# FFN down projection: the last right-hand sums of the seven-product scheme moved from the Vector engine to GpSimd, between the layer-norm gain and shift rows

A Trainium2 kernel in raw Bass, reviewed for correctness before it was run.

## The reference

~~~python
import math
import jax, jax.numpy as jnp
from jax import lax
import numpy as np
D_MODEL = 1024
BATCH = 1
SEQ = 1024
DEPTH = 1
DEC_BATCH = 8
DEC_SEQ = 8
PAST_LEN = 1024
PAGE_SIZE = 128
HEAD_DIM = 64
NSA_HEADS = 8
NSA_KV_HEADS = 2
NSA_GROUP = NSA_HEADS // NSA_KV_HEADS
CMP_BLOCK = 32
CMP_STRIDE = 16
CMP_HIDDEN = 2 * HEAD_DIM
SEL_BLOCK = 64
N_SELECT = 16
WINDOW = 512
FOX_HEADS = 8
N_BUCKETS = 32
MAX_DISTANCE = 128
D_FF = 2816
CONV_W = 3
PLE_DIM = 256
Q_BLOCK = 128
ALPHA = (2.0 * DEPTH) ** 0.25
BETA = (8.0 * DEPTH) ** -0.25
LN_EPS = 1e-5
NSA_Q_W = NSA_HEADS * HEAD_DIM
NSA_KV_W = NSA_KV_HEADS * HEAD_DIM
NSA_GATE_W = NSA_HEADS * 3
FOX_W = FOX_HEADS * HEAD_DIM
IN_SPLITS = (NSA_Q_W, 6 * NSA_KV_W, NSA_GATE_W, FOX_W, FOX_W, FOX_W, FOX_HEADS, D_MODEL, D_MODEL)
D_IN = sum(IN_SPLITS)
kernel_name = "hybrid_nsa_fox_decoder_step"
def layer_norm(x, g, b):
    xf = x.astype(jnp.float32)
    mu = jnp.mean(xf, axis=-1, keepdims=True)
    var = jnp.mean(jnp.square(xf - mu), axis=-1, keepdims=True)
    y = (xf - mu) * lax.rsqrt(var + LN_EPS) * g.astype(jnp.float32) + b.astype(jnp.float32)
    return y.astype(x.dtype)
def masked_softmax(logits, mask):
    l = jnp.where(mask, logits.astype(jnp.float32), -jnp.inf)
    m = jnp.max(l, axis=-1, keepdims=True)
    m = jnp.where(jnp.isfinite(m), m, 0.0)
    e = jnp.where(mask, jnp.exp(l - m), 0.0)
    return e / jnp.maximum(jnp.sum(e, axis=-1, keepdims=True), 1e-30)
def t5_bucket(dist):
    n = jnp.maximum(dist, 0)
    max_exact = N_BUCKETS // 2
    nf = jnp.maximum(n, 1).astype(jnp.float32)
    large = max_exact + (jnp.log(nf / max_exact) / math.log(MAX_DISTANCE / max_exact)
                         * (N_BUCKETS - max_exact)).astype(jnp.int32)
    large = jnp.minimum(large, N_BUCKETS - 1)
    return jnp.where(n < max_exact, n, large)
def to_blocks(a):
    B, T = a.shape[:2]
    return jnp.swapaxes(a.reshape((B, T // Q_BLOCK, Q_BLOCK) + a.shape[2:]), 0, 1)
def from_blocks(a):
    a = jnp.swapaxes(a, 0, 1)
    return a.reshape((a.shape[0], a.shape[1] * a.shape[2]) + a.shape[3:])
def gather_pages(cache, page_table):
    g = cache[page_table]
    return g.reshape((g.shape[0], g.shape[1] * g.shape[2]) + g.shape[3:])
def project(h, w_in, b_forget):
    B, T, _ = h.shape
    z = h @ w_in
    idx = np.cumsum(IN_SPLITS)[:-1].tolist()
    nq, nkv, ng, fq, fk, fv, ff, ga, gb = jnp.split(z, idx, axis=-1)
    nq = nq.reshape(B, T, NSA_KV_HEADS, NSA_GROUP, HEAD_DIM)
    nkv = nkv.reshape(B, T, 6, NSA_KV_HEADS, HEAD_DIM)
    ng = jax.nn.sigmoid(ng.reshape(B, T, NSA_KV_HEADS, NSA_GROUP, 3))
    fq = fq.reshape(B, T, FOX_HEADS, HEAD_DIM)
    fk = fk.reshape(B, T, FOX_HEADS, HEAD_DIM)
    fv = fv.reshape(B, T, FOX_HEADS, HEAD_DIM)
    logf = jax.nn.log_sigmoid((ff + b_forget).astype(jnp.float32))
    return nq, nkv, ng, fq, fk, fv, logf, ga, gb
def compress(raw, pe, w1, w2):
    T = raw.shape[1]
    n_c = (T - CMP_BLOCK) // CMP_STRIDE + 1
    idx = np.arange(n_c)[:, None] * CMP_STRIDE + np.arange(CMP_BLOCK)[None, :]
    blocks = raw[:, idx] + pe[None, None, :, None, :]
    hid = jax.nn.gelu(jnp.einsum('bnlhd,ldk->bnhk', blocks, w1))
    return jnp.einsum('bnhk,kd->bnhd', hid, w2), jnp.asarray(idx[:, -1], dtype=jnp.int32)
def sel_blocks(raw):
    B, T = raw.shape[:2]
    n_sel = -(-T // SEL_BLOCK)
    raw = jnp.pad(raw, ((0, 0), (0, n_sel * SEL_BLOCK - T), (0, 0), (0, 0)))
    return raw.reshape(B, n_sel, SEL_BLOCK, NSA_KV_HEADS, HEAD_DIM)
def nsa_prepare(rows, W):
    kc, cpos = compress(rows[:, :, 0], W['nsa_cmp_pe'][0], W['nsa_cmp_w1'][0], W['nsa_cmp_w2'][0])
    vc, _ = compress(rows[:, :, 1], W['nsa_cmp_pe'][1], W['nsa_cmp_w1'][1], W['nsa_cmp_w2'][1])
    ks = sel_blocks(rows[:, :, 2])
    vs = sel_blocks(rows[:, :, 3])
    n_c, n_sel = kc.shape[1], ks.shape[1]
    start = np.arange(n_c)[:, None] * CMP_STRIDE
    j = np.arange(n_sel)[None, :]
    ov = jnp.asarray((start < (j + 1) * SEL_BLOCK) & (start + CMP_BLOCK > j * SEL_BLOCK), dtype=jnp.float32)
    return kc, vc, cpos, ks, vs, ov
def nsa_block(q, qpos, g, kc, vc, cpos, ks, vs, ov, kw, vw, wpos, tb):
    B, Tq = q.shape[:2]
    scale = HEAD_DIM ** -0.5
    dc = qpos[:, None] - cpos[None, :]
    lc = jnp.einsum('bthgd,bnhd->bhgtn', q, kc).astype(jnp.float32) * scale
    lc = lc + jnp.transpose(tb[t5_bucket(dc)], (2, 3, 0, 1))
    pc = masked_softmax(lc, dc >= 0)
    oc = jnp.einsum('bhgtn,bnhd->bthgd', pc.astype(vc.dtype), vc)
    n_sel = ks.shape[1]
    imp = jnp.einsum('bhgtn,nj->bhtj', pc, ov)
    blk = jnp.arange(n_sel, dtype=jnp.int32)[None, :]
    qblk = (qpos // SEL_BLOCK)[:, None]
    forced = (blk == 0) | (blk == qblk) | (blk == qblk - 1)
    imp = jnp.where(forced, jnp.inf, jnp.where(blk > qblk, -jnp.inf, imp))
    top_s, top_i = lax.top_k(imp, min(N_SELECT, n_sel))
    valid = top_s > -jnp.inf
    bi = jnp.arange(B)[:, None, None, None]
    hi = jnp.arange(NSA_KV_HEADS)[None, :, None, None]
    kg = jnp.transpose(ks, (0, 3, 1, 2, 4))[bi, hi, top_i]
    vg = jnp.transpose(vs, (0, 3, 1, 2, 4))[bi, hi, top_i]
    kpos = top_i[..., None] * SEL_BLOCK + jnp.arange(SEL_BLOCK, dtype=jnp.int32)
    ds = qpos[None, None, :, None, None] - kpos
    bias_s = jax.vmap(lambda tbh, bk: tbh[bk], in_axes=(1, 1), out_axes=1)(tb, t5_bucket(ds))
    ls = jnp.einsum('bthgd,bhtnsd->bhgtns', q, kg).astype(jnp.float32) * scale + jnp.moveaxis(bias_s, -1, 2)
    n_k = top_i.shape[-1] * SEL_BLOCK
    ms = (valid[..., None] & (ds >= 0)).reshape(B, NSA_KV_HEADS, 1, Tq, n_k)
    ps = masked_softmax(ls.reshape(B, NSA_KV_HEADS, NSA_GROUP, Tq, n_k), ms)
    osl = jnp.einsum('bhgtm,bhtmd->bthgd', ps.astype(vs.dtype), vg.reshape(B, NSA_KV_HEADS, Tq, n_k, HEAD_DIM))
    dw = qpos[:, None] - wpos[None, :]
    lw = jnp.einsum('bthgd,bshd->bhgts', q, kw).astype(jnp.float32) * scale
    lw = lw + jnp.transpose(tb[t5_bucket(dw)], (2, 3, 0, 1))
    pw = masked_softmax(lw, (dw >= 0) & (dw < WINDOW) & (wpos[None, :] >= 0))
    ow = jnp.einsum('bhgts,bshd->bthgd', pw.astype(vw.dtype), vw)
    return g[..., 0:1] * oc + g[..., 1:2] * osl + g[..., 2:3] * ow
def fox_block(q, qpos, cq, k, v, ck, kpos):
    scale = HEAD_DIM ** -0.5
    l = jnp.einsum('bthd,bshd->bhts', q, k).astype(jnp.float32) * scale
    l = l + jnp.transpose(cq, (0, 2, 1))[..., None] - jnp.transpose(ck, (0, 2, 1))[:, :, None, :]
    p = masked_softmax(l, kpos[None, :] <= qpos[:, None])
    return jnp.einsum('bhts,bshd->bthd', p.astype(v.dtype), v)
def merge(o_nsa, o_fox, ga, gb, W):
    B, T = o_nsa.shape[:2]
    a = o_nsa.reshape(B, T, NSA_Q_W) @ W['w_branch_a']
    b = o_fox.reshape(B, T, FOX_W) @ W['w_branch_b']
    return (jax.nn.sigmoid(ga) * a + jax.nn.sigmoid(gb) * b) @ W['w_out']
def finish_layer(x, mix, p_emb, conv_prev, W):
    x = layer_norm(ALPHA * x + mix, W['ln1_g'], W['ln1_b'])
    T = x.shape[1]
    u = x @ W['w_ffn_up']
    ext = jnp.concatenate([conv_prev.astype(u.dtype), u], axis=1)
    conv = W['ffn_conv_b'] + sum(W['ffn_conv_w'][k] * ext[:, k:k + T] for k in range(CONV_W))
    f = (jax.nn.gelu(conv) * (x @ W['w_ffn_gate'])) @ W['w_ffn_down']
    x = layer_norm(ALPHA * x + f, W['ln2_g'], W['ln2_b'])
    x = x + jax.nn.sigmoid(x @ W['w_ple_gate']) * (p_emb @ W['w_ple'])
    return x, ext[:, T:]
def prompt_layer(x, p_emb, W, tb):
    B, T = x.shape[:2]
    nq, nkv, ng, fq, fk, fv, logf, ga, gb = project(x, W['w_in'], W['b_forget'])
    kc, vc, cpos, ks, vs, ov = nsa_prepare(nkv[:, :, :4], W)
    kw_pad = jnp.pad(nkv[:, :, 4:], ((0, 0), (WINDOW, 0), (0, 0), (0, 0), (0, 0)))
    c = jnp.cumsum(logf, axis=1)
    kpos = jnp.arange(T, dtype=jnp.int32)
    def block(args):
        i, q_b, g_b, fq_b, c_b = args
        t0 = i * Q_BLOCK
        qpos = t0 + jnp.arange(Q_BLOCK, dtype=jnp.int32)
        kw_b = lax.dynamic_slice_in_dim(kw_pad, t0, WINDOW + Q_BLOCK, axis=1)
        wpos = t0 - WINDOW + jnp.arange(WINDOW + Q_BLOCK, dtype=jnp.int32)
        o_n = nsa_block(q_b, qpos, g_b, kc, vc, cpos, ks, vs, ov, kw_b[:, :, 0], kw_b[:, :, 1], wpos, tb)
        o_f = fox_block(fq_b, qpos, c_b, fk, fv, c, kpos)
        return o_n, o_f
    nb = T // Q_BLOCK
    o_n, o_f = lax.map(block, (jnp.arange(nb, dtype=jnp.int32), to_blocks(nq), to_blocks(ng),
                                to_blocks(fq), to_blocks(c)))
    mix = merge(from_blocks(o_n), from_blocks(o_f), ga, gb, W)
    y, conv_state = finish_layer(x, mix, p_emb, jnp.zeros((B, CONV_W - 1, D_FF), x.dtype), W)
    wb = min(WINDOW, T)
    return y, (jnp.stack([fk, fv], axis=2), logf, nkv[:, :, :4], nkv[:, T - wb:, 4:], conv_state)
def sample_layer(x, p_emb, c_fox_kv, c_fox_logf, c_nsa, win, conv_prev, page_table, W, tb):
    S = x.shape[1]
    nq, nkv, ng, fq, fk, fv, logf, ga, gb = project(x, W['w_in'], W['b_forget'])
    past_nsa = gather_pages(c_nsa, page_table)
    P = past_nsa.shape[1]
    qpos = P + jnp.arange(S, dtype=jnp.int32)
    kc, vc, cpos, ks, vs, ov = nsa_prepare(jnp.concatenate([past_nsa, nkv[:, :, :4]], axis=1), W)
    wb = win.shape[1]
    win_all = jnp.concatenate([win, nkv[:, :, 4:]], axis=1)
    wpos = P - wb + jnp.arange(wb + S, dtype=jnp.int32)
    o_n = nsa_block(nq, qpos, ng, kc, vc, cpos, ks, vs, ov, win_all[:, :, 0], win_all[:, :, 1], wpos, tb)
    past_fox = gather_pages(c_fox_kv, page_table)
    k_all = jnp.concatenate([past_fox[:, :, 0], fk], axis=1)
    v_all = jnp.concatenate([past_fox[:, :, 1], fv], axis=1)
    logf_all = jnp.concatenate([gather_pages(c_fox_logf, page_table).astype(jnp.float32), logf], axis=1)
    c = jnp.cumsum(logf_all, axis=1)
    o_f = fox_block(fq, qpos, c[:, P:], k_all, v_all, c, jnp.arange(P + S, dtype=jnp.int32))
    mix = merge(o_n, o_f, ga, gb, W)
    y, conv_state = finish_layer(x, mix, p_emb, conv_prev, W)
    return y, (jnp.stack([fk, fv], axis=2), logf, nkv[:, :, :4], win_all[:, S:], conv_state)
def setup_inputs(seed: int = 0) -> dict:
    key = jax.random.key(seed)
    ks = jax.random.split(key, 40)
    n_pages = PAST_LEN // PAGE_SIZE
    n_pool = (5 * DEC_BATCH * n_pages) // 4
    wb = min(WINDOW, PAST_LEN)
    def nrm(k, shape, s=1.0):
        return s * jax.random.normal(k, shape, jnp.float32)
    page_table = jax.random.permutation(ks[9], n_pool)[: DEC_BATCH * n_pages].reshape(DEC_BATCH, n_pages).astype(jnp.int32)
    return {
        "x_prompt": nrm(ks[0], (BATCH, SEQ, D_MODEL)),
        "x_sample": nrm(ks[1], (DEC_BATCH, DEC_SEQ, D_MODEL)),
        "p_prompt": nrm(ks[2], (DEPTH, BATCH, SEQ, PLE_DIM)),
        "p_sample": nrm(ks[3], (DEPTH, DEC_BATCH, DEC_SEQ, PLE_DIM)),
        "cache_fox_kv": nrm(ks[4], (DEPTH, n_pool, PAGE_SIZE, 2, FOX_HEADS, HEAD_DIM)),
        "cache_fox_logf": jax.nn.log_sigmoid(4.0 + nrm(ks[5], (DEPTH, n_pool, PAGE_SIZE, FOX_HEADS))),
        "cache_nsa_kv": nrm(ks[6], (DEPTH, n_pool, PAGE_SIZE, 4, NSA_KV_HEADS, HEAD_DIM)),
        "state_nsa_win": nrm(ks[7], (DEPTH, DEC_BATCH, wb, 2, NSA_KV_HEADS, HEAD_DIM)),
        "state_ffn_conv": nrm(ks[8], (DEPTH, DEC_BATCH, CONV_W - 1, D_FF)),
        "page_table": page_table,
        "w_in": nrm(ks[10], (DEPTH, D_MODEL, D_IN), D_MODEL ** -0.5),
        "b_forget": 4.0 + nrm(ks[11], (DEPTH, FOX_HEADS), 0.5),
        "nsa_cmp_pe": nrm(ks[12], (DEPTH, 2, CMP_BLOCK, HEAD_DIM), 0.1),
        "nsa_cmp_w1": nrm(ks[13], (DEPTH, 2, CMP_BLOCK, HEAD_DIM, CMP_HIDDEN), (CMP_BLOCK * HEAD_DIM) ** -0.5),
        "nsa_cmp_w2": nrm(ks[14], (DEPTH, 2, CMP_HIDDEN, HEAD_DIM), CMP_HIDDEN ** -0.5),
        "rel_bias": nrm(ks[15], (N_BUCKETS, NSA_HEADS), 0.5),
        "w_branch_a": nrm(ks[16], (DEPTH, NSA_Q_W, D_MODEL), NSA_Q_W ** -0.5),
        "w_branch_b": nrm(ks[17], (DEPTH, FOX_W, D_MODEL), FOX_W ** -0.5),
        "w_out": nrm(ks[18], (DEPTH, D_MODEL, D_MODEL), BETA * D_MODEL ** -0.5),
        "ln1_g": 1.0 + nrm(ks[19], (DEPTH, D_MODEL), 0.05),
        "ln1_b": nrm(ks[20], (DEPTH, D_MODEL), 0.02),
        "ln2_g": 1.0 + nrm(ks[21], (DEPTH, D_MODEL), 0.05),
        "ln2_b": nrm(ks[22], (DEPTH, D_MODEL), 0.02),
        "w_ffn_up": nrm(ks[23], (DEPTH, D_MODEL, D_FF), D_MODEL ** -0.5),
        "w_ffn_gate": nrm(ks[24], (DEPTH, D_MODEL, D_FF), D_MODEL ** -0.5),
        "ffn_conv_w": nrm(ks[25], (DEPTH, CONV_W, D_FF), CONV_W ** -0.5),
        "ffn_conv_b": nrm(ks[26], (DEPTH, D_FF), 0.02),
        "w_ffn_down": nrm(ks[27], (DEPTH, D_FF, D_MODEL), BETA * D_FF ** -0.5),
        "w_ple": nrm(ks[28], (DEPTH, PLE_DIM, D_MODEL), PLE_DIM ** -0.5),
        "w_ple_gate": nrm(ks[29], (DEPTH, D_MODEL, D_MODEL), D_MODEL ** -0.5),
    }
def reference(x_prompt, x_sample, p_prompt, p_sample, cache_fox_kv, cache_fox_logf, cache_nsa_kv,
              state_nsa_win, state_ffn_conv, page_table, w_in, b_forget, nsa_cmp_pe, nsa_cmp_w1,
              nsa_cmp_w2, rel_bias, w_branch_a, w_branch_b, w_out, ln1_g, ln1_b, ln2_g, ln2_b,
              w_ffn_up, w_ffn_gate, ffn_conv_w, ffn_conv_b, w_ffn_down, w_ple, w_ple_gate):
    tb = rel_bias.reshape(N_BUCKETS, NSA_KV_HEADS, NSA_GROUP)
    xp, xs = x_prompt, x_sample
    st_p, st_s = [], []
    for i in range(DEPTH):
        W = {
            'w_in': w_in[i], 'b_forget': b_forget[i], 'nsa_cmp_pe': nsa_cmp_pe[i],
            'nsa_cmp_w1': nsa_cmp_w1[i], 'nsa_cmp_w2': nsa_cmp_w2[i], 'w_branch_a': w_branch_a[i],
            'w_branch_b': w_branch_b[i], 'w_out': w_out[i], 'ln1_g': ln1_g[i], 'ln1_b': ln1_b[i],
            'ln2_g': ln2_g[i], 'ln2_b': ln2_b[i], 'w_ffn_up': w_ffn_up[i], 'w_ffn_gate': w_ffn_gate[i],
            'ffn_conv_w': ffn_conv_w[i], 'ffn_conv_b': ffn_conv_b[i], 'w_ffn_down': w_ffn_down[i],
            'w_ple': w_ple[i], 'w_ple_gate': w_ple_gate[i],
        }
        xp, sp = prompt_layer(xp, p_prompt[i], W, tb)
        xs, ss = sample_layer(xs, p_sample[i], cache_fox_kv[i], cache_fox_logf[i], cache_nsa_kv[i],
                              state_nsa_win[i], state_ffn_conv[i], page_table, W, tb)
        st_p.append(sp)
        st_s.append(ss)
    def stk(lst, j):
        return jnp.stack([s[j] for s in lst])
    return (xp, xs, stk(st_p, 0), stk(st_s, 0), stk(st_p, 1), stk(st_s, 1), stk(st_p, 2), stk(st_s, 2),
            stk(st_p, 3), stk(st_s, 3), stk(st_p, 4), stk(st_s, 4))
_drawn_inputs = setup_inputs
def setup_inputs(seed=0):
    import zlib
    import numpy as np
    out = dict(_drawn_inputs(seed))
    spreads = {}
    factors = {'cache_fox_logf': 8.0,
     'cache_nsa_kv': 3.882,
     'nsa_cmp_pe': 7.068,
     'rel_bias': 4.936,
     'ln1_b': 2.818,
     'ln2_b': 3.15,
     'ffn_conv_b': 8.0}
    for name, (base, spread) in spreads.items():
        noise = np.random.default_rng([zlib.crc32(name.encode()), seed]).standard_normal(out[name].shape)
        drawn = base * np.exp(spread * noise) if base else spread * noise
        out[name] = __import__('jax').numpy.asarray(drawn.astype(out[name].dtype))
    for name, factor in factors.items():
        out[name] = (out[name] * factor).astype(out[name].dtype)
    return out
~~~

## The kernel before

This version passed the check below.

Parts that the change does not touch are left out, as marked.

~~~python
from contextlib import ExitStack
import concourse.bass as bass
from concourse import mybir
F32 = mybir.dt.float32
I32 = mybir.dt.int32
ALU = mybir.AluOpType
ACT = mybir.ActivationFunctionType
P = 128
D = 1024
KD = D // P
T = 1024
NREQ, TQ = 8, 8
PAST = 1024
PAGE = 128
NPAGE = PAST // PAGE
R = T + NREQ * TQ
NT = (R + P - 1) // P
RP = NT * P
NTP = T // P
HD = 64
NG, NKVH = 4, 2
FW = 512
CMP_N = (T - 32) // 16 + 1
WINDOW = 512
SEL = 64
DFF = 2816
NFF = DFF // P
PLE = 256
ALPHA = 2.0 ** 0.25
EPS = 1e-5
SCALE = HD ** -0.5
NEG = -1.0e30
FLOOR = 1.0e29
TINY = 1e-30
C_NQ, C_KV, C_FQ, C_FK = 0, 512, 1304, 1816
C_GA, C_GB = 2848, 3872
W_N = 1824
DIST0 = PAST + TQ - 1
NDIST = 1160
BLOCKS = ((0, 363), (363, 363), (726, R - 726))
HALF, PIECE = R // 2, R // 4
QUERY_BLOCKS, QUERY_N = 4, R // 4
CMP, SLC, WIN, FOX = 0, 1, 2, 3
def split(w, n=512):
    return [(s, min(n, w - s)) for s in range(0, w, n)]
class Core:
    def __init__(self, nc, dram, ctx):
        self.nc, self.dram, self.ctx, self.live = nc, dram, ctx, []
        self.ps = ctx.enter_context(nc.psum_tensor("ps", [P, 8, 512], F32))
        self.bank = self.ps[:].rearrange("p b n -> p (b n)")
    def sems(self, *names):
        new = [self.nc.alloc_semaphore(name=n) for n in names]
# ... lines 53 to 57 left out
    def scratch(self, name, shape):
        return self.nc.dram_tensor(name, shape, F32, kind="Internal").ap()
# ... lines 60 to 105 left out
PIECES = ((0, 512), (512, 800), (800, 1312), (1312, W_N))
# ... lines 107 to 113 left out
def project_rows(k, keep, io):
# ... lines 115 to 133 left out
    def rows_sync(sp):
        def load(i):
            t0, m = tiles[i]
            sp.dma_start(x_rows[0:m, i % 2, :], io["x_all"][t0:t0 + m, :]).then_inc(x_in[i % 2], 16)
        def forget_pages(some):
            for b, p in some:
                page = sp.value_load(keep.page_ids[0:1, b * NPAGE + p:b * NPAGE + p + 1], min_val=0, max_val=cache_pages - 1)
# ... lines 141 to 278 left out
COMPRESSOR_DMAS = 6
# ... lines 280 to 296 left out
def prepare_prompt(k, keep, io, rows):
    nc, ps, bank = k.nc, k.ps, k.bank
    rows_sync, rows_tensor, rows_scalar, rows_vector, rows_gpsimd = rows
    LOW, HIGH = 0, 7
    with ExitStack() as local:
# ... lines 302 to 448 left out
        def _(dve):
# ... lines 450 to 487 left out
            step(nc.vector.tensor_scalar(z[:], z[:], 0.0, None, ALU.min))
            nc.vector.tensor_tensor(logf[:], z[:], w[:], ALU.subtract).then_inc(logf_done, 1)
            save(0)
            dve.wait_ge(logfT_done, 2)
            dve.wait_ge(table_set, 2)
            nc.vector.tensor_tensor_scan(neg_c[:], one[0:8].broadcast_to([8, T]), logfT[:, 0:T], 0.0, ALU.mult,
                                         ALU.subtract).then_inc(sums_done, 1)
            dve.wait_ge(cw_in, 16 * COMPRESSOR_DMAS)
            for l in range(16):
# ... lines 497 to 516 left out
            nc.vector.tensor_tensor_scan(past[:, 0:PAST + TQ], one[0:NREQ * 8].broadcast_to([NREQ * 8, PAST + TQ]), past[:, 0:PAST + TQ], 0.0,
                                         ALU.mult, ALU.subtract).then_inc(past_set, 1)
            dve.wait_ge(past_set, 1)
            nc.vector.tensor_copy(past[:, PAST + TQ:].rearrange("p (b t) -> p b t", t=TQ),
# ... lines 521 to 546 left out
TILE_ORDER = (6, 0, 5, 1, 4, 2, 3, 7)
FIRST_TILE, LAST_TILE = TILE_ORDER[0], TILE_ORDER[-1]
ORDER = ((CMP, 0), (SLC, 0), (SLC, 1), (WIN, 0), (CMP, 1), (WIN, 1), (FOX, 0), (FOX, 1))
GROUPS, BIG = (SLC, CMP, WIN, FOX), (SLC, WIN, FOX)
PAIRS = [Pair((t * NTP + y) * 8 + x, t, i, br, j)
         for t in range(2) for y, i in enumerate(TILE_ORDER) for x, (br, j) in enumerate(ORDER)]
NPAIR, AHEAD, VALUES_BEHIND = len(PAIRS), 3, 2
TURNED_BEFORE = [sum(len(q.chunks) for q in PAIRS[:n]) for n in range(NPAIR + 1)]
FOX_SPLITS = [sum(q.branch == FOX and q.i > 0 for q in PAIRS[:n]) for n in range(NPAIR + 1)]
TURN_BANKS = (4, 5, 7)
# ... lines 557 to 872 left out
TILES = [(i * P, min(P, R - i * P)) for i in range(NT)]
LAST = NT - 1
NJ = NFF // 2
DOWN = (1, 6, 2, 5, 3, 7, 4)
STREAM = ([(1, j, "B11") for j in range(NJ)] + [(6, j, b) for j in range(NJ) for b in ("B12", "B11", "B22")] +
          [(2, j, "B21") for j in range(NJ)] + [(5, j, b) for j in range(NJ) for b in ("B12", "B11")] + [(3, j, "B22") for j in range(NJ)])
RING = 16
UNIT_BANKS = (6, 0, 2)
UNITS = [(i, n) for i in [*range(NT - 2), LAST, LAST - 1] for n in range(2)]
TAIL = 2 + 2 * NREQ
OUT_ORDER = (0, 4, 1, 5, 2, 6, 3, 7, 8)
OUT_TILES = [TILES[i] for i in OUT_ORDER]
NPAIRS_F = NFF // 2
UP, GATE = 0, 1
STEPS = [(0, UP, 0), (0, GATE, 0), (0, UP, 1), (0, GATE, 1)] + [(n, side, q) for n in range(1, NPAIRS_F) for side in (UP, GATE) for q in range(2)]
NSTEP = len(STEPS)
PRODUCTS = (1, 6, 7, 5, 2, 4, 3)
BANK_OF = {1: 0, 2: 0, 6: 1, 5: 2, 3: 2, 7: 3, 4: 3}
DVE_STEPS = 5
A_SIDE, B_SIDE, GA_SIDE, GB_SIDE = range(4)
NPAIRS_M = KD // 2
M_STEPS = [(q, n, side) for q in range(2) for n in range(NPAIRS_M) for side in range(4)]
NSTEP_M = len(M_STEPS)
# ... lines 896 to 902 left out
def factors(slot, kk, values, sums, q):
# ... lines 904 to 907 left out
    return {1: (a11, values[:, 0:h, low]), 6: (s2, t2), 7: (a21, values[:, 0:h, high]), 5: (s1, t1),
            2: (a12, values[:, h:kk, low]), 4: (a22, t4), 3: (s4, values[:, h:kk, high])}
def down_steps(z, j):
    return sum(NJ + 4 if y in (7, 4) else NJ + 3 for y in DOWN[:DOWN.index(z)]) + (j + 1 if j < NJ - 1 else NJ + 4 if z in (7, 4) else NJ + 3)
def down_banks(z, i):
# ... lines 913 to 983 left out
ARENA = 33416
NPAIR_R = NREQ // 2
HALVES = NPAGE // 2
# ... lines 987 to 1024 left out
class Ring:
    BANKS = (0, 1, 2)
# ... lines 1027 to 1114 left out
def left_sums(nc, pool, slot, kk, done, before):
    (a11, a12, a21, a22), (s1, s2, s4) = quarters(slot, kk)
    nc.gpsimd.tensor_tensor(s1, a21, a22, ALU.add).then_inc(done, 1)
    pool.wait_ge(done, before + 1)
    nc.gpsimd.tensor_tensor(s2, s1, a11, ALU.subtract).then_inc(done, 1)
    nc.gpsimd.tensor_tensor(a21, a11, a21, ALU.subtract).then_inc(done, 1)
    pool.wait_ge(done, before + 2)
    nc.gpsimd.tensor_tensor(s4, a12, s2, ALU.subtract).then_inc(done, 1)
def first_right_sums(nc, dve, values, kk, sums, q, done, before):
    low, high = pieces(q)
    t1, t2 = sums[0], sums[1]
    nc.vector.tensor_tensor(t1, values[:, 0:kk // 2, high], values[:, 0:kk // 2, low], ALU.subtract).then_inc(done, 1)
    dve.wait_ge(done, before + 1)
    nc.vector.tensor_tensor(t2, values[:, kk // 2:kk, high], t1, ALU.subtract).then_inc(done, 1)
def last_right_sums(nc, dve, values, kk, sums, q, done, before):
    low, high = pieces(q)
    b12 = values[:, 0:kk // 2, high]
    nc.vector.tensor_tensor(b12, values[:, kk // 2:kk, high], b12, ALU.subtract).then_inc(done, 1)
    dve.wait_ge(done, before + 2)
    nc.vector.tensor_tensor(sums[2], values[:, kk // 2:kk, low], sums[1], ALU.subtract).then_inc(done, 1)
def weights_there(n, side):
    return (32 if side == A_SIDE else 16) * (n + 1)
def request_attention(k, keep, io, arena, x_back, m_there):
    nc, ps, bank = k.nc, k.ps, k.bank
    F0, F1, S0, S1, W = 3, 4, 5, 6, 7
    CMP_AT, SLC_NEW, WIN_NEW, IMP_AT, SAME_AT = 0, 64, 128, 0, 32
    N_ = NPAIR_R
# ... lines 1142 to 1157 left out
    CONSTS, BIASES = 5, 32
    CMP_C, SLC_C, WIN_C, FOX_C = 0, 1, 2, 3
# ... lines 1160 to 1738 left out
def trunk(k, keep, io, arena, x_back, m_there):
# ... lines 1740 to 1742 left out
    with ExitStack() as local:
        def sb(name, shape):
            return local.enter_context(nc.sbuf_tensor(name, shape, F32))
# ... lines 1746 to 1748 left out
        stats, moments, rstd = sb("stats", [P, 2, 2, 6]), sb("moments", [P, 2, 2]), sb("rstd", [P, 2])
        mergedT, hT = at.merged, at.hT
        m_summed, o_summed = keep.m_summed, keep.o_summed
        (m_products, mx_summed, m_first, m_low, m_step, m_sig, m_half, m_gated, merged) = k.sems(
            "merge_products", "merge_x_summed", "merge_first_saved", "merge_low_saved",
            "merge_step", "merge_sig", "merge_half", "merge_gated", "merged_done")
        o_there = k.sems(*(f"w_out{c}_in" for c in range(KD)))
        x_first = k.sems(*(f"x_first{j}_in" for j in range(4)))
        x_there = k.sems(*(f"x_rows{j}_in" for j in range(4)))
        (ln_in, set_up, product1, evacuated1, folded1, stat_done1, aggregated1, std_done1, rstd_done1, normed1, turned1,
         saved1, full_done) = k.sems(
            "ln_in", "set_up", "product1", "evacuated1", "folded1", "stat_done1", "aggregated1", "std_done1",
            "rstd_done1", "normed1", "turned1", "saved1", "full_done")
        stored1 = k.sems("x1_stored0", "x1_stored1")
        f_there = k.sems("ug_w0_in", "ug_w1_in")
        (taps_in, prev_in, prev_turned, prevT_saved, zeroed, x_summed, w_summed, f_products, first_saved, pair_step, low_saved,
         rows_set, conv_step, conv_ready, gelu_done, h_done, tail_set, tail_turned, tail_saved, tail_out) = k.sems(
            "taps_in", "prev_in", "prev_turned", "prevT_saved", "zeroed", "x_summed", "w_summed", "ug_products",
            "first_saved", "pair_step", "low_saved", "rows_set", "conv_step", "conv_ready", "gelu_done", "h_done", "tail_set",
            "tail_turned", "tail_saved", "tail_out")
        k.retire(over)
        d_there = k.sems(*(f"w_down{e}_in" for e in range(RING)))
        late_in = k.sems(*(f"w_late{j}_in" for j in range(NJ)))
        x1_there = k.sems(*(f"x1_rows{i}_in" for i in range(NT)))
        (gb2_in, d_step, h_summed, s4_summed, t_step, t_made, first_kept, both_kept, c11_read, rows_set2, p5_read, p7_read, c12_read,
         c21_read, folded2, rows_done, stat_done2, aggregated2, std_done2, rstd_done2, normed2, turned2, saved2,
         full_done2) = k.sems(
            "gb2_in", "down_step", "h_summed", "s4_summed", "down_t_step", "down_t_made", "first_kept", "both_kept",
            "c11_read", "rows_set2", "p5_read", "p7_read", "c12_read", "c21_read", "folded2", "rows_done", "stat_done2",
            "aggregated2", "std_done2", "rstd_done2", "normed2", "turned2", "saved2", "full_done2")
        (wp_in, p_in, p_turned, unit_done, gate_folded, fold_step, sig_done, weighted, y_done, y_out) = k.sems(
            "ple_w_in", "p_in", "p_turned", "unit_done", "gate_folded", "fold_step", "ple_sig", "ple_weighted",
            "y_done", "y_out")
        w_up = io["w_ffn_up"][0].rearrange("(k p) f -> p k f", p=P)
        w_ffn_gate = io["w_ffn_gate"][0].rearrange("(k p) f -> p k f", p=P)
        MERGED = 2 * NPAIRS_M
        def m_until(u, product):
            return len(PRODUCTS) * u + PRODUCTS.index(product) + 1
        def m_step_of(q, n, side):
            return M_STEPS.index((q, n, side))
        block = local.enter_context(nc.Block())
        @block.sync
        def _(sp):
            sp.wait_ge(m_products, 1)
            merge_weights(sp, at, io, m_there, 0, GB_SIDE)
            for c in (2, 3):
                sp.dma_start(at.w_out[:, c, :], io["w_out"][0][c * P:(c + 1) * P, :]).then_inc(o_there[c], 16)
            for z in range(1, 2 * NPAIRS_M):
                for side in range(4):
# ... lines 1798 to 1822 left out
            def released(z, j, b):
                if z == 6 and b != "B22":
                    sp.wait_ge(t_made, j + 1)
                elif z == 5 and b == "B11":
                    sp.wait_ge(t_made, NJ + j + 1)
                else:
                    sp.wait_ge(d_step, down_steps(z, j))
            def down_piece(m):
                z, j, b = STREAM[m]
# ... lines 1832 to 1834 left out
            def late_pieces(j, low, high):
                for b, cols in ((low, slice(0, 512)), (high, slice(512, 1024))):
                    sp.dma_start(at.hT[:, 2 * j, cols], down_source(io, j, b)).then_inc(late_in[j], 16)
            for n in range(NPAIRS_F):
                if n + 1 < NPAIRS_F:
# ... lines 1840 to 1856 left out
            for m in range(RING, STREAM.index((2, 0, "B21"))):
                down_piece(m)
            for i, (t0, m) in enumerate(TILES):
                sp.dma_start(at.rows2[i][0:m, :], io["x1_rows"][t0:t0 + m, :]).then_inc(x1_there[i], 16)
            first_late = STREAM.index((3, 0, "B22"))
            for m in range(STREAM.index((2, 0, "B21")), first_late):
                down_piece(m)
            for j in range(NJ):
                down_piece(first_late + j)
                sp.wait_ge(s4_summed, j + 1)
                sp.wait_ge(d_step, down_steps(5, j))
                late_pieces(j, "B22", "B12")
            for j in range(NJ):
                sp.wait_ge(d_step, down_steps(7, j))
                late_pieces(j, "B21", "B11")
            sp.dma_start(at.p_rows[:], io["p_all"].rearrange("(i p) f -> p i f", p=P)).then_inc(p_in, 16)
            for c in range(KD):
                sp.wait_ge(d_step, down_steps(4, c // 2))
                sp.dma_start(at.w_pg[:, c, :], io["w_ple_gate"][0][c * P:(c + 1) * P, :]).then_inc(wp_in, 16)
            sp.wait_ge(d_step, down_steps(4, 4))
            for c in range(2):
                sp.dma_start(at.w_pp[:, c, :], io["w_ple"][0][c * P:(c + 1) * P, :]).then_inc(wp_in, 16)
            for q, (i, n) in enumerate(UNITS):
                t0, m = TILES[i]
                sp.wait_ge(y_done, q + 1)
                sp.dma_start(io["o_y"][t0:t0 + m, n * 512:(n + 1) * 512], at.rows2[i][0:m, n * 512:(n + 1) * 512]).then_inc(y_out, 16)
# ... lines 1883 to 1885 left out
        def _(pe):
            def seventh(first, z, factor, done):
# ... lines 1888 to 1892 left out
                mm.then_inc(done, 1)
            for u, (q, n, side) in enumerate(M_STEPS):
                first, gate = 4 * (u % 2), side >= GA_SIDE
                values = (keep.qT, keep.qfT, x, x)[side]
# ... lines 1897 to 1906 left out
                for z in PRODUCTS:
# ... lines 1908 to 1918 left out
                    seventh(first, z, f[z], m_products)
            for i, (t0, m) in enumerate(OUT_TILES):
                q = 2 * (i % 3)
                if i == 0:
# ... lines 1923 to 1989 left out
                products(u)
                if STEPS[u][1:] == (GATE, 1):
                    tails(STEPS[u][0])
            def down_operands(z, j):
                even, odd = at.hT[:, 2 * j, :], at.hT[:, 2 * j + 1, :]
                a11, a21, a12, a22 = even[:, 0:512], even[:, 512:T], odd[:, 0:512], odd[:, 512:T]
                left = {1: a11, 6: a11, 2: a12, 3: a12, 5: a21, 7: at.s3[:, j, :], 4: a22}[z]
                if z in (7, 4):
                    return left, a12
                b = {1: "B11", 6: "B22", 2: "B21", 5: "B12", 3: "B22"}[z]
                return left, at.ring[down_slot(z, j, b)[0]]
            def operands_there(z, j):
                if z == 1:
                    pe.wait_ge(h_done, 2 * j + 1)
                if z == 6:
                    pe.wait_ge(h_summed, 3 * j + 3)
                if z == 3:
                    pe.wait_ge(s4_summed, j + 1)
                if z in (1, 2, 3):
                    slot, count = down_slot(z, j, {1: "B11", 2: "B21", 3: "B22"}[z])
                    pe.wait_ge(d_there[slot], count)
                else:
                    pe.wait_ge(t_made, NJ * (6, 5, 7, 4).index(z) + j + 1)
            def bank_free(z, i):
                if z == 6 and i == 0:
                    pe.wait_ge(pair_step, DVE_STEPS * NSTEP)
                    pe.wait_ge(low_saved, NSTEP)
                    pe.wait_ge(tail_saved, NFF)
                if z == 2:
                    pe.wait_ge(first_kept, i + 1)
                if z == 5:
                    pe.wait_ge(both_kept, i + 1)
                if z == 3:
                    pe.wait_ge(p5_read, i + 1)
                if z == 7:
                    pe.wait_ge(c11_read, i + 1)
                if z == 4:
                    pe.wait_ge(p7_read, i + 1)
            def sample_rows(z, j):
                if j == 0:
                    pe.wait_ge(c12_read, 2)
                pe.wait_ge(late_in[j], 32 if z == 7 else 64)
                for odd, cols in ((0, slice(512, T)), (1, slice(0, 512))):
                    mm = pe.matmul(ps[odd * HD:(odd + 1) * HD, 5 if z == 7 else 4, :], at.hT[:, 2 * j + odd, T:R], at.hT[:, 2 * j, cols],
                                   start=(j == 0), stop=(j == NJ - 1))
                return mm
            pe.wait_ge(pair_step, DVE_STEPS * (NSTEP - 1))
            pe.wait_ge(low_saved, NSTEP - 1)
            for z in DOWN:
                for j in range(NJ):
                    operands_there(z, j)
                    left, moving = down_operands(z, j)
                    for i in range(4):
                        if j == 0:
                            bank_free(z, i)
                        mm = pe.matmul(ps[:, (0 if z in (1, 2, 7, 4) else 4) + i, :], left[:, i * P:(i + 1) * P], moving,
                                       start=(j == 0 and z in (1, 6, 5, 7)), stop=(j == NJ - 1), skip_group_check=z in (2, 3, 4))
                        if j == NJ - 1:
                            mm.then_inc(d_step, 1)
                    if z in (7, 4):
                        mm = sample_rows(z, j)
                    if j < NJ - 1 or z in (7, 4):
                        mm.then_inc(d_step, 1)
            pe.wait_ge(p_turned, 1)
            pe.wait_ge(prevT_saved, 1)
            pe.wait_ge(tail_saved, NFF)
            pe.wait_ge(wp_in, 16 * (KD + 2))
            for q, (i, n) in enumerate(UNITS):
                t0, m = TILES[i]
                b = UNIT_BANKS[q % 3]
                cols = slice(n * 512, (n + 1) * 512)
                if q == 0:
                    pe.wait_ge(c12_read, 4)
                elif q < 3:
                    pe.wait_ge(c21_read, 2 * q)
                else:
# ... lines 2066 to 2077 left out
        def _(act):
            def deviation(i, aggregated, std_done):
                t0, m = TILES[i]
                act.wait_ge(aggregated, i + 1)
                nc.scalar.activation(rstd[0:m, i % 2:i % 2 + 1], moments[0:m, i % 2, 1:2], ACT.Sqrt, bias=eps[0:m, :]).then_inc(std_done, 1)
            def scale(i, tiles, gain, shift, turned, saved):
# ... lines 2084 to 2088 left out
                ins.then_inc(saved, 2)
            for u, (q, n, side) in enumerate(M_STEPS):
                first, low = 4 * (u % 2), pieces(q)[0]
                act.wait_ge(m_products, m_until(u, 1))
# ... lines 2093 to 2120 left out
            act.wait_ge(zeroed, 2)
            for u, (n, side, q) in enumerate(STEPS):
                first, low = 4 * (u % 2), pieces(q)[0]
                act.wait_ge(f_products, products_until(u, 1))
# ... lines 2125 to 2155 left out
            for i in range(4):
                act.wait_ge(d_step, down_banks(1, i))
                nc.scalar.copy(at.partial[i], ps[:, i, :]).then_inc(first_kept, 1)
            def sigmoid(q):
                i, n = UNITS[q]
# ... lines 2161 to 2182 left out
        def _(dve):
# ... lines 2184 to 2203 left out
            def norm(i, slot, std_done, rstd_done, normed):
# ... lines 2205 to 2208 left out
                nc.vector.tensor_scalar(slot[0:m, :], slot[0:m, :], moments[0:m, i % 2, 0:1], rstd[0:m, i % 2:i % 2 + 1],
                                        ALU.subtract, ALU.mult).then_inc(normed, 1)
            def halves_sums(values, kk, sums, q, done, before):
                first_right_sums(nc, dve, values, kk, sums, q, done, before)
# ... lines 2213 to 2236 left out
            def merge_sides(u):
# ... lines 2238 to 2243 left out
                nc.vector.tensor_tensor(c12, both, c, ALU.add).then_inc(m_step, 1)
            for u, (q, n, side) in enumerate(M_STEPS):
                merge_middle(u)
                if (q, n, side) == (0, 0, A_SIDE):
# ... lines 2248 to 2283 left out
            def convolve(n, e):
# ... lines 2285 to 2289 left out
                if n:
                    dve.wait_ge(h_done, 2 * n - 1 + e)
                elif e == 0:
                    dve.wait_ge(full_done, 2 * NT)
                    for z in range(2):
# ... lines 2295 to 2305 left out
            dve.wait_ge(taps_in, 64)
            for u, (n, side, q) in enumerate(STEPS):
                first, done = 4 * (u % 2), DVE_STEPS * u
                b, c, d = (ps[:, first + j, 0:PIECE] for j in (1, 2, 3))
# ... lines 2310 to 2317 left out
                else:
                    c12, c21, c22 = at.hT[:, 2 * n, high], at.hT[:, 2 * n + 1, low], at.hT[:, 2 * n + 1, high]
                    if n == NPAIRS_F - 1:
                        dve.wait_ge(h_done, 2 * n)
# ... lines 2322 to 2334 left out
                if u == 0:
                    norm(LAST, at.rows1[:, LAST % 4, :], std_done1, rstd_done1, normed1)
                    turned_rows(LAST)
                if u == 1:
                    embedding_sums(1)
                dve.wait_ge(f_products, products_until(u, 4))
                nc.vector.tensor_tensor(c21, both, d, ALU.add).then_inc(pair_step, 1)
                dve.wait_ge(f_products, products_until(u, 3))
                nc.vector.tensor_tensor(c12, both, c, ALU.add).then_inc(pair_step, 1)
            def piece_there(z, j, b):
                slot, count = down_slot(z, j, b)
                dve.wait_ge(d_there[slot], count)
                return at.ring[slot]
            def t1(j):
                b12, b11 = piece_there(5, j, "B12"), piece_there(5, j, "B11")
                nc.vector.tensor_tensor(b12, b12, b11, ALU.subtract).then_inc(t_made, 1)
            def t2(j):
                b12, b11, b22 = (piece_there(6, j, b) for b in ("B12", "B11", "B22"))
                nc.vector.tensor_tensor(b12, b12, b11, ALU.subtract).then_inc(t_step, 1)
                dve.wait_ge(t_step, j + 1)
                nc.vector.tensor_tensor(b22, b22, b12, ALU.subtract).then_inc(t_made, 1)
            def late_operands(j):
                return at.hT[:, 2 * j, 0:512], at.hT[:, 2 * j, 512:T], at.hT[:, 2 * j + 1, 0:512]
            def t3(j):
                b22, b12, t = late_operands(j)
                dve.wait_ge(late_in[j], 32)
                dve.wait_ge(d_step, down_steps(3, j))
                nc.vector.tensor_tensor(t, b22, b12, ALU.subtract).then_inc(t_made, 1)
            def t4(j):
                b21, b11, t = late_operands(j)
                dve.wait_ge(late_in[j], 64)
                dve.wait_ge(d_step, down_steps(7, j))
                nc.vector.tensor_tensor(t, b21, t, ALU.subtract).then_inc(t_step, 1)
                dve.wait_ge(t_step, NJ + j + 1)
                nc.vector.tensor_tensor(t, t, b11, ALU.subtract).then_inc(t_made, 1)
            def half_row(i, n):
                return at.rows2[i][:, n * 512:(n + 1) * 512]
            for j in range(NJ):
                t2(j)
            for i in range(4):
                u = at.partial[i]
                dve.wait_ge(first_kept, i + 1)
                dve.wait_ge(d_step, down_banks(6, i))
                nc.vector.tensor_tensor(u, u, ps[:, 4 + i, :], ALU.add).then_inc(both_kept, 1)
            for j in range(6):
                t1(j)
            for i in range(4):
                r = half_row(i, 0)
                dve.wait_ge(x1_there[i], 16)
                dve.wait_ge(d_step, down_banks(2, i))
                nc.vector.scalar_tensor_tensor(out=r, in0=r, scalar=ALPHA, in1=ps[:, i, :], op0=ALU.mult, op1=ALU.add).then_inc(c11_read, 1)
            dve.wait_ge(both_kept, 4)
            for i in range(4):
                r = half_row(i, 1)
                nc.vector.scalar_tensor_tensor(out=r, in0=r, scalar=ALPHA, in1=at.partial[i], op0=ALU.mult, op1=ALU.add).then_inc(rows_set2, 1)
            for j in range(6, NJ):
                t1(j)
            for i in range(4):
                r = half_row(4 + i, 0)
                dve.wait_ge(x1_there[4 + i], 16)
                nc.vector.scalar_tensor_tensor(out=r, in0=r, scalar=ALPHA, in1=at.partial[i], op0=ALU.mult, op1=ALU.add).then_inc(rows_set2, 1)
            for i in range(4):
                r = half_row(4 + i, 1)
                dve.wait_ge(d_step, down_banks(5, i))
                nc.vector.scalar_tensor_tensor(out=r, in0=r, scalar=ALPHA, in1=ps[:, 4 + i, :], op0=ALU.mult, op1=ALU.add).then_inc(p5_read, 1)
            for i in range(4):
                r = half_row(4 + i, 1)
                dve.wait_ge(p5_read, i + 1)
                nc.vector.tensor_tensor(r, r, at.partial[i], ALU.add).then_inc(rows_set2, 1)
            for j in range(NJ - 1):
                t3(j)
            for i in range(4):
                r = half_row(i, 1)
                dve.wait_ge(rows_set2, i + 1)
                dve.wait_ge(d_step, down_banks(3, i))
                nc.vector.tensor_tensor(r, r, ps[:, 4 + i, :], ALU.add).then_inc(c12_read, 1)
            t3(NJ - 1)
            dve.wait_ge(rows_set2, 12)
            def stats_of(i):
                if i < 4:
                    dve.wait_ge(c11_read, i + 1)
                    evacuated, done = c12_read, i + 1
                elif i < LAST:
                    dve.wait_ge(p7_read, i - 3)
                    evacuated, done = c21_read, i - 3
                else:
                    evacuated, done = rows_done, 2
                moments_of(i, at.rows2[i], evacuated, done, stat_done2, aggregated2)
            def norm_and_turn(i):
                t0, m = TILES[i]
                norm(i, at.rows2[i], std_done2, rstd_done2, normed2)
                dve.wait_ge(normed2, i + 1)
                turn_blocks(nc, x[:, :, t0:t0 + m], at.rows2[i][0:m, :]).then_inc(turned2, 2)
            stats_of(0)
            for i in range(4):
                if i < 3:
                    stats_of(i + 1)
                norm_and_turn(i)
            for j in range(7):
                t4(j)
            for i in range(4):
                r = half_row(4 + i, 1)
                dve.wait_ge(d_step, down_banks(7, i))
                nc.vector.tensor_tensor(r, r, ps[:, i, :], ALU.add).then_inc(p7_read, 1)
            for j in range(7, NJ):
                t4(j)
            dve.wait_ge(p_in, 16)
            for c in range(2):
                for q in range(4):
                    for z in range(4):
                        ins = nc.vector.transpose(
                            at.pT[q * 32:(q + 1) * 32, c, :].rearrange("p (i t) -> p i t", i=NT)[:, :, z * 32:(z + 1) * 32],
                            at.p_rows[z * 32:(z + 1) * 32, :, c * P + q * 32:c * P + (q + 1) * 32])
            ins.then_inc(p_turned, 1)
            m = TILES[LAST][1]
            dve.wait_ge(x1_there[LAST], 16)
            dve.wait_ge(d_step, down_steps(7, NJ - 1))
            r = at.rows2[LAST][0:m, 512:D]
            nc.vector.scalar_tensor_tensor(out=r, in0=r, scalar=ALPHA, in1=ps[0:m, 5, :], op0=ALU.mult, op1=ALU.add).then_inc(folded2, 1)
            dve.wait_ge(folded2, 1)
            nc.vector.tensor_tensor(r, r, ps[HD:HD + m, 5, :], ALU.add).then_inc(rows_done, 1)
            for i in range(4):
                r = half_row(4 + i, 0)
                dve.wait_ge(d_step, down_banks(4, i))
                nc.vector.tensor_tensor(r, r, ps[:, i, :], ALU.add).then_inc(c21_read, 1)
            r = at.rows2[LAST][0:m, 0:512]
            dve.wait_ge(d_step, down_steps(4, NJ - 1))
            nc.vector.scalar_tensor_tensor(out=r, in0=r, scalar=ALPHA, in1=ps[0:m, 4, :], op0=ALU.mult, op1=ALU.add).then_inc(folded2, 1)
            dve.wait_ge(folded2, 2)
            nc.vector.tensor_tensor(r, r, ps[HD:HD + m, 4, :], ALU.add).then_inc(rows_done, 1)
            def unit(q):
                i, n = UNITS[q]
                t0, m = TILES[i]
                b = UNIT_BANKS[q % 3]
                g = at.sig_p[0:m, q % 3, :]
# ... lines 2470 to 2499 left out
        def _(pool):
# ... lines 2501 to 2535 left out
            def weight_sums(c):
                pool.wait_ge(f_there[c % 2], 16 * (c // 2 + 1))
                left_sums(nc, pool, at.slots[c % 2], KD, w_summed, 4 * c)
            for i, (t0, m) in enumerate(OUT_TILES):
                if i == LAST - 2:
                    pool.wait_ge(merged, MERGED)
# ... lines 2542 to 2558 left out
            for n in range(NPAIRS_F):
# ... lines 2560 to 2579 left out
                for e in range(2):
                    c = at.conv_last if (n, e) == (NPAIRS_F - 1, 1) else at.conv[e]
                    nc.gpsimd.tensor_tensor(at.hT[:, 2 * n + e, :], at.hT[:, 2 * n + e, :], c, ALU.mult).then_inc(h_done, 1)
                if n + 1 < NPAIRS_F:
                    weight_sums(2 * n + 3)
            pool.wait_ge(h_done, NFF)
            pool.wait_ge(f_products, len(PRODUCTS) * NSTEP)
            for j in range(NJ):
                a11, a21, a22 = at.hT[:, 2 * j, 0:512], at.hT[:, 2 * j, 512:T], at.hT[:, 2 * j + 1, 512:T]
                nc.gpsimd.tensor_tensor(at.s3[:, j, :], a11, a21, ALU.subtract).then_inc(h_summed, 1)
                pool.wait_ge(h_summed, 3 * j + 1)
                nc.gpsimd.tensor_tensor(a21, a21, a22, ALU.add).then_inc(h_summed, 1)
                pool.wait_ge(d_step, down_steps(1, j))
                pool.wait_ge(h_summed, 3 * j + 2)
                nc.gpsimd.tensor_tensor(a11, a21, a11, ALU.subtract).then_inc(h_summed, 1)
            pool.wait_ge(h_summed, 3 * NJ)
            for j in range(NJ):
                second, a12 = at.hT[:, 2 * j, 0:512], at.hT[:, 2 * j + 1, 0:512]
                pool.wait_ge(d_step, down_steps(2, j))
                nc.gpsimd.tensor_tensor(a12, a12, second, ALU.subtract).then_inc(s4_summed, 1)
            pool.wait_ge(d_step, down_steps(3, NJ - 1))
            for dst, row in ((at.gain2, io["ln2_g"][0]), (at.shift2, io["ln2_b"][0])):
                pool.dma_start(dst, bass.AP(row.tensor, row.offset, [[0, P], [1, D]])).then_inc(gb2_in, 16)
            pool.wait_ge(gb2_in, 32)
            for i, (t0, m) in enumerate(TILES):
                r = at.rows2[i][0:m, :]
                pool.wait_ge(turned2, 2 * i + 2)
                nc.gpsimd.tensor_tensor(r, r, at.gain2[0:m, :], ALU.mult).then_inc(full_done2, 1)
                pool.wait_ge(full_done2, 2 * i + 1)
                nc.gpsimd.tensor_tensor(r, r, at.shift2[0:m, :], ALU.add).then_inc(full_done2, 1)
class Keep:
    pass
def hybrid_nsa_fox_step(nc, io):
    with ExitStack() as ctx:
        k = Core(nc, io, ctx)
        keep = Keep()
        io["rev"] = k.scratch("rev_dram", (8, 2 * NDIST))
        io["bias_rows"] = k.scratch("bias_rows", (8, P, 2 * NDIST))
        io["neg_sums"] = k.scratch("neg_sums", (8, T))
        io["x1_rows"] = k.scratch("x1_rows", (R, D))
        io["x_turned"] = k.scratch("x_turned", (P, KD * RP))
        io["gate_rows"] = k.scratch("gate_rows", (NREQ * TQ, 24))
        io["neg_past"] = k.scratch("neg_past", (NREQ * 8, PAST + NREQ * TQ))
        io["neg_rows"] = k.scratch("neg_rows", (NREQ * 8 * TQ, PAST + NREQ * TQ))
        def sb(stack, name, shape):
            return stack.enter_context(nc.sbuf_tensor(name, shape, F32))
        keep.ident = sb(ctx, "ident", [P, P])
        keep.gates = sb(ctx, "gates", [P, NT, 24])
        keep.xT = sb(ctx, "xT", [P, KD, RP])
        keep.queries = sb(ctx, "queries", [P, 8 * R + 4])
        keep.qT = keep.queries[:, 0:4 * R].rearrange("p (g r) -> p g r", g=NG)
        keep.qfT = keep.queries[:, 4 * R:8 * R].rearrange("p (g r) -> p g r", g=4)
# ... lines 2632 to 2635 left out
        keep.page_ids = ctx.enter_context(nc.sbuf_tensor("page_ids", [1, NREQ * NPAGE], I32))
# ... lines 2637 to 2643 left out
        x_back = [nc.alloc_semaphore(name=f"x_back{half}") for half in range(2)]
        keep.m_summed, keep.o_summed = nc.alloc_semaphore(name="merge_w_summed"), nc.alloc_semaphore(name="merge_o_summed")
        m_there = [nc.alloc_semaphore(name=f"merge_w{e}_in") for e in range(4)]
# ... lines 2647 to 2674 left out
_OUTS = [("y", (R, D)), ("fox_kv", (RP, 2 * FW)), ("logf", (RP, 8)), ("nsa_kv", (RP, 512)),
         ("win_rows", (RP, 256)), ("win_sample", (NREQ, WINDOW, 256)),
         ("conv_prompt", (2, DFF)), ("conv_sample", (2 * NREQ, DFF))]
def kernel(**inputs):
# ... lines 2679 to 2690 left out
    for name, a in given.items():
        arrays[f"in_{name}"] = a
        args[name] = nc.dram_tensor(f"in_{name}", a.shape, mybir.dt.from_np(a.dtype), kind="ExternalInput").ap()
    for name, shape in _OUTS:
        args["o_" + name] = nc.dram_tensor(f"out_{name}", shape, F32, kind="ExternalOutput").ap()
# ... lines 2696 to 2708 left out
~~~

## The change

The down projection runs as seven block products, and the last product needs a right-hand operand (`t4`) that can be formed only once the seventh-product step on the same operand has read its old value. The change takes these eleven two-instruction sums off the Vector engine, which is busy there with normalisation and PSUM folding. GpSimd now does them in small groups between the gain-and-shift work of the first four row tiles. Two new semaphores, `t4_step` and `t4_made`, carry the order, and the Tensor engine waits on `t4_made` before each step of the last product.

~~~diff
--- before.py
+++ after.py
@@ -1769,12 +1769,12 @@
         k.retire(over)
         d_there = k.sems(*(f"w_down{e}_in" for e in range(RING)))
         late_in = k.sems(*(f"w_late{j}_in" for j in range(NJ)))
         x1_there = k.sems(*(f"x1_rows{i}_in" for i in range(NT)))
-        (gb2_in, d_step, h_summed, s4_summed, t_step, t_made, first_kept, both_kept, c11_read, rows_set2, p5_read, p7_read, c12_read,
+        (gb2_in, d_step, h_summed, s4_summed, t_step, t_made, t4_step, t4_made, first_kept, both_kept, c11_read, rows_set2, p5_read, p7_read, c12_read,
          c21_read, folded2, rows_done, stat_done2, aggregated2, std_done2, rstd_done2, normed2, turned2, saved2,
          full_done2) = k.sems(
-            "gb2_in", "down_step", "h_summed", "s4_summed", "down_t_step", "down_t_made", "first_kept", "both_kept",
+            "gb2_in", "down_step", "h_summed", "s4_summed", "down_t_step", "down_t_made", "down_t4_step", "down_t4_made", "first_kept", "both_kept",
             "c11_read", "rows_set2", "p5_read", "p7_read", "c12_read", "c21_read", "folded2", "rows_done", "stat_done2",
             "aggregated2", "std_done2", "rstd_done2", "normed2", "turned2", "saved2", "full_done2")
         (wp_in, p_in, p_turned, unit_done, gate_folded, fold_step, sig_done, weighted, y_done, y_out) = k.sems(
             "ple_w_in", "p_in", "p_turned", "unit_done", "gate_folded", "fold_step", "ple_sig", "ple_weighted",
@@ -2007,10 +2007,12 @@
                     pe.wait_ge(s4_summed, j + 1)
                 if z in (1, 2, 3):
                     slot, count = down_slot(z, j, {1: "B11", 2: "B21", 3: "B22"}[z])
                     pe.wait_ge(d_there[slot], count)
+                elif z == 4:
+                    pe.wait_ge(t4_made, j + 1)
                 else:
-                    pe.wait_ge(t_made, NJ * (6, 5, 7, 4).index(z) + j + 1)
+                    pe.wait_ge(t_made, NJ * (6, 5, 7).index(z) + j + 1)
             def bank_free(z, i):
                 if z == 6 and i == 0:
                     pe.wait_ge(pair_step, DVE_STEPS * NSTEP)
                     pe.wait_ge(low_saved, NSTEP)
@@ -2352,22 +2354,13 @@
                 b12, b11, b22 = (piece_there(6, j, b) for b in ("B12", "B11", "B22"))
                 nc.vector.tensor_tensor(b12, b12, b11, ALU.subtract).then_inc(t_step, 1)
                 dve.wait_ge(t_step, j + 1)
                 nc.vector.tensor_tensor(b22, b22, b12, ALU.subtract).then_inc(t_made, 1)
-            def late_operands(j):
-                return at.hT[:, 2 * j, 0:512], at.hT[:, 2 * j, 512:T], at.hT[:, 2 * j + 1, 0:512]
             def t3(j):
-                b22, b12, t = late_operands(j)
+                b22, b12, t = at.hT[:, 2 * j, 0:512], at.hT[:, 2 * j, 512:T], at.hT[:, 2 * j + 1, 0:512]
                 dve.wait_ge(late_in[j], 32)
                 dve.wait_ge(d_step, down_steps(3, j))
                 nc.vector.tensor_tensor(t, b22, b12, ALU.subtract).then_inc(t_made, 1)
-            def t4(j):
-                b21, b11, t = late_operands(j)
-                dve.wait_ge(late_in[j], 64)
-                dve.wait_ge(d_step, down_steps(7, j))
-                nc.vector.tensor_tensor(t, b21, t, ALU.subtract).then_inc(t_step, 1)
-                dve.wait_ge(t_step, NJ + j + 1)
-                nc.vector.tensor_tensor(t, t, b11, ALU.subtract).then_inc(t_made, 1)
             def half_row(i, n):
                 return at.rows2[i][:, n * 512:(n + 1) * 512]
             for j in range(NJ):
                 t2(j)
@@ -2429,16 +2422,12 @@
             for i in range(4):
                 if i < 3:
                     stats_of(i + 1)
                 norm_and_turn(i)
-            for j in range(7):
-                t4(j)
             for i in range(4):
                 r = half_row(4 + i, 1)
                 dve.wait_ge(d_step, down_banks(7, i))
                 nc.vector.tensor_tensor(r, r, ps[:, i, :], ALU.add).then_inc(p7_read, 1)
-            for j in range(7, NJ):
-                t4(j)
             dve.wait_ge(p_in, 16)
             for c in range(2):
                 for q in range(4):
                     for z in range(4):
@@ -2600,14 +2589,28 @@
             pool.wait_ge(d_step, down_steps(3, NJ - 1))
             for dst, row in ((at.gain2, io["ln2_g"][0]), (at.shift2, io["ln2_b"][0])):
                 pool.dma_start(dst, bass.AP(row.tensor, row.offset, [[0, P], [1, D]])).then_inc(gb2_in, 16)
             pool.wait_ge(gb2_in, 32)
-            for i, (t0, m) in enumerate(TILES):
+            def full_rows(i):
+                m = TILES[i][1]
                 r = at.rows2[i][0:m, :]
                 pool.wait_ge(turned2, 2 * i + 2)
                 nc.gpsimd.tensor_tensor(r, r, at.gain2[0:m, :], ALU.mult).then_inc(full_done2, 1)
                 pool.wait_ge(full_done2, 2 * i + 1)
                 nc.gpsimd.tensor_tensor(r, r, at.shift2[0:m, :], ALU.add).then_inc(full_done2, 1)
+            def t4(j):
+                b21, b11, t = at.hT[:, 2 * j, 0:512], at.hT[:, 2 * j, 512:T], at.hT[:, 2 * j + 1, 0:512]
+                pool.wait_ge(late_in[j], 64)
+                pool.wait_ge(d_step, down_steps(7, j))
+                nc.gpsimd.tensor_tensor(t, b21, t, ALU.subtract).then_inc(t4_step, 1)
+                pool.wait_ge(t4_step, j + 1)
+                nc.gpsimd.tensor_tensor(t, t, b11, ALU.subtract).then_inc(t4_made, 1)
+            for i, some in enumerate(((0, 1), (2, 3, 4), (5, 6, 7), (8, 9, 10))):
+                full_rows(i)
+                for j in some:
+                    t4(j)
+            for i in range(4, NT):
+                full_rows(i)
 class Keep:
     pass
 def hybrid_nsa_fox_step(nc, io):
     with ExitStack() as ctx:
~~~

## The check

The check is the build for the chip, then a run in the instruction-level simulator with its race detector on. The run must end, and the outputs must be finite and agree with the reference within bounds. The ways it can end:

A. it passes
B. a data race: two accesses to the same memory (SBUF, PSUM or DRAM) that nothing orders, a PSUM bank conflict among them
C. a semaphore race: a wait that different increments can meet, or an increment or clear that is not ordered with a wait and can change what the wait sees
D. deadlock or hang: instructions wait on each other for ever, whether the build finds the cycle, the simulator stops, or the run times out
E. NaN or inf turns up in an output or on the way
F. wrong values: finite, but they differ from the reference by more than the check allows
G. a read of memory that was never written or still holds another tile's data, or an access out of bounds
H. the build refuses the kernel: no space, an operand or instruction that the hardware rules do not allow, or a check of the builder such as low-precision accumulation
I. the chip stops the program with an error

## The review, before the run

**Counts.** `DOWN` is (1, 6, 2, 5, 3, 7, 4) with NJ = 11. The first five products each raise `d_step` by 14, so 70 stands before product 7. `down_steps(7, j)` is 71 to 80 for j = 0 to 9 and 85 for j = 10. `down_banks(7, i)` is 81 to 84. Product 4 runs from 86 to 100. GpSimd waits on exactly the values that the Vector engine used to wait on.

**The operand `t` = `hT[:, 2j+1, 0:512]`.**
- `t3` on the Vector engine writes it. PE waits for that through `t_made` at 2·11+j+1 and reads it in product 7.
- GpSimd overwrites it after `pool.wait_ge(d_step, down_steps(7, j))`, so both the earlier write and the PE read are ordered.
- The second subtract follows `pool.wait_ge(t4_step, j + 1)`, which closes the read-after-write on GpSimd.
- PE reads the result after `pe.wait_ge(t4_made, j + 1)`. `t4_made` has one increment per j, all from GpSimd in program order.

**The operands B21 and B11 in `hT[:, 2j, :]`.**
- SP loads them only after `down_steps(7, j)`, and GpSimd waits for `late_in[j]` at 64. The first 32 were met before PE could finish product 7 step j, so the 64 cannot be met by the wrong transfers.
- For j = 0 to 4 the next writer is the `w_pg`/`w_pp` load. It is gated by product 4 steps, and those steps come after `t4_made`. The chain GpSimd, PE, SP replaces Vector, PE, SP.

**Old semaphores.** `t_made` now ends at 33. The order (6, 5, 7) keeps its indices, and SP waits on it only for products 6 and 5. `t_step` ends at 11 and only `t2` waits on it. The unpacking has 26 targets and 26 names, in the same order.

**Deadlock.**
- `full_rows(0..3)` need `turned2` up to 8, from `norm_and_turn(0..3)`. The Vector engine ran those before any `t4` in the old version too, so neither they nor the ScalarE deviations they use can depend on product 4.
- `t4(10)` therefore waits only on `full_rows(3)` and on product 7.
- Product 4 also needs `p7_read`. The Vector engine now reaches that straight after `norm_and_turn(3)`, with no `t4` in front.
- `full_rows(4)` onward comes after all eleven `t4`, as the rows from product 4 require. No cycle remains.

**Order the Vector engine may have lost.**
- The `pT` transposes used to follow waits on `down_steps(7, 10)`. They still wait on `p_in`, and SP issues that load after waiting on every `down_steps(7, j)`, so product 7 is still finished.
- `pT` cannot share bytes with the `t4` operands, because PE reads those in product 4 while `p_turned` waits on none of it.
- The fold of the last tile has its own `down_steps(7, NJ - 1)` wait.
- `rows_set2` ≥ 12 still precedes the folds.

**PSUM.** GpSimd touches only SBUF. Product 4 enters bank i after `p7_read` ≥ i+1. Sample rows go to bank 4 after `c12_read` ≥ 2. The fold of bank 5 is on another bank.

**GpSimd row work.** `full_done2` keeps its sequence 2i+1, 2i+2. The interleaved `t4` use other semaphores and other memory.

**Numerics and legality.** The operands are fp32, of equal shapes, and the in-place access pattern is identical. GpSimd subtracts of this form already run in `left_sums`. The formula B21 − t − B11 is unchanged.

**Least trust.** The semaphore supply and the arena map are not in view. Two more semaphores are allocated after `k.retire(over)`. The Trainium skill's overview gives 256 per core. The trunk's visible allocations come to about 136, which leaves room unless the earlier live ones are many.

Chances: A 89%, B 3%, C 2%, D 2%, E 0.5%, F 1%, G 0.5%, H 1.5%, I 0.5%.

Forecast: A

## The result

The version passed the check. It also gave the right result on a Trainium2 chip.

## Which parts matter

Each of these was run through the same check:

- the change without its part at lines 2011 to 2012 (from `else:`) of the kernel before: deadlocked ("DeadlockException: Deadlock detected! / simulate(): machine quiescent with 33 timeline(s) still parked — deadlock: /   core 0 I-13650: parked on SemWait { wait: SyncWait { sync_type: semaphore, id: 249, ant_name: Some("down_step"), wait_mode: sem_ge_imm, wait_value: Some(86), wait_reg: None }, receive_overhead_ns: 0 }")
- the change without its part at lines 2356 to 2369 (from `def late_operands(j):`) of the kernel before: passed the check
- the change without its part at lines 2604 to 2610 (from `for i, (t0, m) in enumerate(TILES):`) of the kernel before: deadlocked ("DeadlockException: Deadlock detected! / simulate(): machine quiescent with 33 timeline(s) still parked — deadlock: /   core 0 I-13650: parked on SemWait { wait: SyncWait { sync_type: semaphore, id: 249, ant_name: Some("down_step"), wait_mode: sem_ge_imm, wait_value: Some(86), wait_reg: None }, receive_overhead_ns: 0 }")

## Why

The change moves one producer to another engine. It holds because the orders that the sums need are now given by semaphores.

**The count that links PE and the sums.** `t_made` now has 33 increments: 11 each from `t2`, `t1` and `t3`. PE waits for product 4 on `pe.wait_ge(t4_made, j + 1)`, and GpSimd gives one increment per j.

Two runs show that this link is needed.
- With the old PE wait kept, product 4 step 0 asks for `t_made` at 11·3+0+1 = 34. PE's wait stands before its first product 4 increment, and no instruction is left that could make the 34th.
- With the GpSimd part left out, PE waits for `t4_made` at 1, and nothing increments it.

Both stops print the same wait, `down_step` at 86. By the counts, 70 stands before product 7 and 85 after it, so 86 is `down_steps(4, 0)`. That is SP's wait before its first `w_pg` load. In code order PE's product 4 wait comes before the increment to 86, and SP's load comes after it. SP waits for PE, and PE waits for an increment that does not exist. The printed wait is the victim's.

**The overwritten operand.** `t` is `at.hT[:, 2 * j + 1, 0:512]`. The Vector engine writes it in `t3`, PE reads it in product 7, and GpSimd overwrites it. The line `pool.wait_ge(d_step, down_steps(7, j))` comes after PE's read, and that read came after `t3` through `t_made`. Without this wait only `late_in[j]` would stand in front, and SP issues the second pair of pieces after the same `d_step` value. A shortfall there might therefore be covered by the load (not run).

**The two-step sum.** `pool.wait_ge(t4_step, j + 1)` stands between the first subtract and the second, which reads `t`. Dropping it would leave a same-engine read after write with no wait (not run).

**The loaded pieces.** `late_in[j]` gets 32 from the first two transfers and 64 from all four. Each wait asks for the sum of everything issued by then, so no partial completion can meet it.

**The interleaving.** The groups hold 2+3+3+3 = 11 sums, and `t4(10)` follows `full_rows(3)`. That needs `turned2` at 8, which comes from `norm_and_turn(0..3)`. The Vector engine runs these before its product 7 folds and without product 4.

A sum placed after `full_rows(4)` would close a cycle. Row tile 4's statistics name `c21_read` as their condition, that fold waits on `down_banks(4, 0)`, and product 4 cannot finish before all eleven sums (not run).

**What the Vector engine lost.** The `pT` transposes no longer follow the sums. They still wait on `p_in`, and SP issues that load after all the `down_steps(7, j)` waits. PE reads the `t4` operands in product 4 without any order against the transposes, so a shared byte would already have been a race in the earlier version, which passed.

**What stays open.** Keeping the definitions at lines 2356 to 2369 passed, as it should: their `t4` is called nowhere, so that run says nothing about order. No run removes a GpSimd wait by itself, and no time is shown, so whether the move is faster is not settled.

## On a chip

This version gave the right result on a Trainium2 chip, so one thing that stays open is other timings than the ones met there. The Trainium skill's GPSIMD page says that consecutive Pool instructions do not hold the eight cores together; here both subtracts cover the same partitions and `t4_step` stands between them. The same page says that GpSimd shares its SBUF interfaces with VectorE, and by the skill pages that blocking costs time; how much it costs here is not shown.

## The review in hindsight

The forecast was right. The deciding step was to work out real values of `d_step` (70 before product 7, 85 after it, 86 to 100 for product 4), and then to check that `full_rows(0..3)` need `norm_and_turn(0..3)` and no step of product 4, while `full_rows(4)` comes after all eleven sums. That ruled out a cycle through product 4. Two of the three runs with a part left out did deadlock, but through a missing increment and not through such a cycle.

The statement that `t_made` now ends at 33 was also the right number: the old wait would have asked for 34.

The supply of semaphores, one of the two things named as least trusted, was a fair doubt, since the allocator is left out above. The passing build settled it. The id 249 in the tool message does not by itself show how many remain, because the way ids are handed out is not shown.

No real flaw is visible in the argument.

## What to carry to other kernels

When a producer moves to another engine, change its increments and every wait on them together: the two runs that did only half stopped for ever. Compute the final count of the old semaphore and compare it with the largest value anyone still waits for. In a deadlock message, turn the printed value back into a step; here both messages named a victim (SP at 86), while PE held things up on a semaphore that the printed line does not show.
